# A change to a kernel

A Trainium2 kernel in raw Bass. Each change is traced through the code before it is run; then its result is given, and at the end why.

## The inputs

From the reference program:

~~~python
D_MODEL = 1024
BATCH = 1
SEQ = 1024
DEPTH = 1
DEC_BATCH = 8
DEC_SEQ = 4
PAST_LEN = 512
PAGE_SIZE = 128
CONV_W = D_MODEL // 4
POOL_W = D_MODEL // 4
N_HEADS = 8
HEAD_DIM = (D_MODEL - CONV_W - POOL_W) // N_HEADS
NSA_W = N_HEADS * HEAD_DIM
KV_HEADS = 2
GQA_GROUP = N_HEADS // KV_HEADS
KV_W = KV_HEADS * HEAD_DIM
CONV_WIDTH = 31
CONV_BUF = CONV_WIDTH - 1
POOL_WINDOWS = (2, 4, 8, 16)
POOL_GROUP_W = POOL_W // len(POOL_WINDOWS)
POOL_BUF = max(POOL_WINDOWS) - 1
CMP_STRIDE = 16
CMP_BLOCK = 2 * CMP_STRIDE
SLC_BLOCK = 64
SLC_TOPK = 16
WINDOW = 512
Q_BLOCK = 128
NUM_BUCKETS = 32
MAX_DISTANCE = 128
D_FF = -(-(8 * D_MODEL) // (3 * 256)) * 256
EPS = 1e-6
NEG = -1e30
FORCE = 1e4
OFF_POOL = 2 * CONV_W
OFF_Q = OFF_POOL + POOL_W
OFF_KV = OFF_Q + NSA_W
OFF_GATE = OFF_KV + 6 * KV_W
IN_W = OFF_GATE + 3 * N_HEADS
kernel_name = 'hybrid_conv_pool_nsa_decoder_step'
~~~

The reference program's inputs, by name, type and shape:

~~~text
x_prompt: float32 [1, 1024, 1024]
x_sample: float32 [8, 4, 1024]
cache_cmp_kv: float32 [1, 40, 128, 2, 2, 64]
cache_slc_kv: float32 [1, 40, 128, 2, 2, 64]
cache_win_kv: float32 [1, 8, 512, 2, 2, 64]
state_conv: float32 [1, 8, 30, 256]
state_pool: float32 [1, 8, 15, 256]
page_table: int32 [8, 4]
rel_bias: float32 [32, 8]
norm1: float32 [1, 1024]
w_in: float32 [1, 1024, 2072]
conv_dw: float32 [1, 31, 256]
conv_b: float32 [1, 256]
conv_ln_g: float32 [1, 256]
conv_ln_b: float32 [1, 256]
pool_w: float32 [1, 4, 64, 64]
pool_scale: float32 [1, 256]
cmp_pe_k: float32 [1, 32, 64]
cmp_wk: float32 [1, 32, 64, 64]
cmp_pe_v: float32 [1, 32, 64]
cmp_wv: float32 [1, 32, 64, 64]
w_out: float32 [1, 1024, 1024]
norm2: float32 [1, 1024]
w_gu: float32 [1, 1024, 5632]
w_down: float32 [1, 2816, 1024]
final_norm: float32 [1024]
~~~

## The kernel

This version passes the check below. Parts that the changes do not touch are left out, as marked.

~~~python
import math
from contextlib import ExitStack
import numpy as np
import concourse.bass as bass
from concourse import mybir
F32 = mybir.dt.float32
F32R = mybir.dt.float32r
I32 = mybir.dt.int32
ALU = mybir.AluOpType
ACT = mybir.ActivationFunctionType
AX = mybir.AxisListType.X
P = 128
D = 1024
T = 1024
NB, NS = 8, 4
TS = NB * NS
TT = T + TS
NT = T // P
KD = D // P
PAST, PAGE = 512, 128
NPG = PAST // PAGE
CONV_W, POOL_W, NH, HD, KVH = 256, 256, 8, 64, 2
GQ = NH // KVH
# ... lines 24 to 30 left out
KF = DFF // P
# ... lines 32 to 42 left out
FT = 2
NF = KF // FT
# ... lines 45 to 99 left out
def tile_rows(i):
    return P if i < NT else TS
SJOBS = [(G, br) for G in range(2) for br in range(3)]
NSJ = len(SJOBS)
# ... lines 104 to 109 left out
GROUPS = [(i, g, br) for i in range(NT) for g in range(KVH) for br in (1, 2, 0)]
NG = len(GROUPS)
# ... lines 112 to 125 left out
    places, last, at = [], [0] * 4, 0
# ... lines 127 to 149 left out
            keys += [("P", j, k) for k in range(len(s_groups(j)))]
# ... lines 151 to 160 left out
def build(nc, A, out):
    ctx = ExitStack()
    with ctx:
        def sem(name):
            return ctx.enter_context(nc.semaphore(name))
        def sb(name, shape, at=ctx, dt=F32):
            return at.enter_context(nc.sbuf_tensor(name, shape, dt))
# ... lines 168 to 171 left out
        bank = [t[:, 512 * k:512 * k + 512] for t in (psA, psB, psC, psD) for k in range(2)]
# ... lines 173 to 175 left out
        featT = sb("featT", [P, KD, TT])
        gB = sb("gB", [P, D])
# ... lines 178 to 180 left out
        stat, ms, rstd = small[:, 2:11], small[:, 11:20], small[:, 20:29]
# ... lines 182 to 206 left out
        yc = ring[:, 3 * TT:5 * TT].rearrange("p (c t) -> p c t", c=2)
        kvw = sb("kvw", [P, KD, KVG], early)
        dT = sb("dT", [P, 2, TT], early)
# ... lines 210 to 215 left out
        newcols = sb("newcols", [P, 4, TS], early)
        yflat = ybuf[:, :, :].rearrange("p c n -> p (c n)")
        xn = [yflat[:, 0:D], yflat[:, D:2 * D]]
        sig = pl[:, 0, 0:TT]
        sqjunk = pl[:, 1, 0:D]
# ... lines 221 to 236 left out
        behind = (5 * TT + KD * KVG + 2 * TT + 2 * P) - (8 * NPG * 256 + NPT * 512 + 2 * (KC_N - 1) + 3 * P + 24 * P)
# ... lines 238 to 242 left out
        WP = (64, T, 5 * P)
        wide = sb("wide", [P, 2, GQ, WP[1]], late2)
        narrow = sb("narrow", [P, 2 * GQ * (WP[2] + WP[0])], late2)
# ... lines 246 to 249 left out
        def prob(n, r):
# ... lines 251 to 253 left out
            at = (0 if br == 2 else 2 * GQ * WP[2]) + (GQ * k + r) * WP[br]
            return narrow[:, at:at + WP[br]]
        def p_scores(n, r):
            b = PLACES[GQ * n + r][0]
            return scores[b // 2][:, 512 * (b % 2):]
        def page_slot(pj, b):
            return pages[:, 4 * pj + b] if pj < 2 else \
                wide[:, pj - 2, b, :].rearrange("p (n c) -> p n c", n=NPG)
# ... lines 262 to 273 stand in the diff
        xn2 = sb("xn2", [P, 2, D], back0)
        back0.close()
        aH = sb("aH", [P, 2, FT, TT], dt=F32R)
        aL = sb("aL", [P, 2, FT, TT], dt=F32R)
        yT = featT
        yo = [xflat for xflat in (hid[:, :, :].rearrange("p a b -> p (a b)")[:, 0:D],
                                  wraw[:, 0].rearrange("p k n -> p (k n)"))]
        aH_sq = yT[:, 0, 0:D]
        sqb = wraw[:, 1].rearrange("p k n -> p (k n)")
        scratch = nc.dram_tensor("bias_scratch", [NH, P, BAND], F32, kind="Internal")
        names = (
# ... lines 285 to 289 left out
            "mix_done pool_mm newcols_done last_turn last_ev stores pzero "
            "late_zero turn_fill turn_drain page_in0 page_in1 page_in2 page_in3 cmpw_in0 cmpw_in1 cmpw_in2 cmpw_used cmp_mm pos_done cmp_ev posr_in "
            "gate_mm gate_ev qbd_done score_mm score_in exp_done probT_used keys_used out_done rec_done scaled o_ev "
            "x2_in mixH_done mixL_done raw_in0 raw_in1 wH_done wL_done unit_mm back_ev back_turn x_add "
            "sq3 ms3 rstd3 xn3 turn3 evac3a evac3d silu_done hid_done aH_done aL_done y_add gain2_in gain3_in "
# ... lines 295 to 299 left out
        lnchunks = [(0, 512), (512, 512), (T, TS)]
# ... lines 301 to 303 left out
        def ext_cols(t, c, at, w, start, ext, lo):
            parts = []
            if at < T:
                n = min(w, T - at)
                parts.append((0, n, t[:, c, start + at:start + at + n]))
            if at + w > T:
                parts.append((T - at, w, smp(t[:, c, :], start + T, ext, lo, NS)))
            return parts
        def half(w, par):
            return (w - par) // 2 if isinstance(w, int) else (w - par) // 2
# ... lines 314 to 329 left out
        def _(sp):
            sp.dma_start(cpk[:, :], A["c_pack"]).then_inc(s["const_in"], 16)
            sp.dma_start(distt, A["c_dist"]).then_inc(s["table_in"], 16)
            sp.dma_start(rbias[0:32, :], A["rel_bias"]).then_inc(s["table_in"], 16)
            for t in range(NS):
                sp.dma_start(rbias4[32 * t:32 * t + 32, :], A["rel_bias"]).then_inc(s["table_in"], 16)
            sp.dma_start(gB[:, :], A["norm1"].to_broadcast([P, D])).then_inc(s["gain_in"], 16)
            def load_x(dst, i):
                n = tile_rows(i)
                src = A["x_prompt"][0, P * i:P * i + P, :] if i < NT else A["x_sample"].rearrange("b t d -> (b t) d")
                return sp.dma_start(dst[0:n, :], src)
# ... lines 341 to 351 left out
            for i in range(2):
                load_x(xring[:, i], i).then_inc(s[f"x_in{i}"], 16)
# ... lines 354 to 356 left out
            sp.dma_start(stin[0:120, 2, :], A["state_pool"][0].rearrange("b t c -> (b t) c")).then_inc(s["state_in"], 16)
# ... lines 358 to 360 left out
            with nc.allow_non_contiguous_dma(reason="per-channel vectors"):
                for t, name in ((convb, "conv_b"), (lng, "conv_ln_g"), (lnb, "conv_ln_b"), (pscale, "pool_scale")):
                    sp.dma_start(t, A[name][0].rearrange("(c p) -> p c", p=P)).then_inc(s["chan_in"], 16)
# ... lines 364 to 366 left out
            for i in range(2, NT + 1):
                sp.wait_ge(s["xn_done"], i - 1)
                load_x(xring[:, i % 2], i).then_inc(s[f"x_in{i % 2}"], 16)
            sp.dma_start(kvw[:, :, :], w_in[:, :, OFF_KV:]).then_inc(s["kvw_in"], 16)
            sp.wait_ge(s["pzero"], 1)
            for g in range(4):
                r = slice(HD * (g % 2), HD * (g % 2) + HD)
                sp.dma_start(poolbd[r, g // 2, r], A["pool_w"][0, g]).then_inc(s["poolw_in"], 16)
            sp.dma_start(tri[:, :], A["c_tri"]).then_inc(s["tri_in"], 16)
# ... lines 376 to 378 left out
            sp.dma_start(posr[:, 0, 0:HD], A["cmp_pe_k"][0]).then_inc(s["posr_in"], 16)
            sp.dma_start(posr[:, 0, HD:P], A["cmp_pe_k"][0]).then_inc(s["posr_in"], 16)
            sp.dma_start(posr[:, 1, 0:HD], A["cmp_pe_v"][0]).then_inc(s["posr_in"], 16)
            sp.dma_start(posr[:, 1, HD:P], A["cmp_pe_v"][0]).then_inc(s["posr_in"], 16)
            page = []
            for m in range(3, NZ):
                load_z(m)
                for b in range(len(page), min(NB, 2 * (m - 2))):
                    page.append([sp.value_load(A["page_table"][b:b + 1, n:n + 1], min_val=0, max_val=NPHYS - 1)
                                 for n in range(NPG)])
            for b in range(NB):
# ... lines 390 to 394 left out
                for n in range(NPG):
                    sp.dma_start(pages[:, b, n, :], A["cache_cmp_kv"][0].rearrange("f p a g d -> f p (a g d)")[
                        bass.ds(page[b][n], 1), :, :].rearrange("f p n -> (f p) n")).then_inc(cpage[b], 16)
            sp.wait_ge(s["late_zero"], 2)
            def load_cmpw(q):
# ... lines 400 to 402 left out
                w = A["cmp_wv" if kv else "cmp_wk"][0, l0:l0 + 8].rearrange("l d e -> d l e")
# ... lines 404 to 406 left out
            def load_pages(pj):
# ... lines 408 to 410 left out
                for b in range(4):
# ... lines 412 to 414 left out
                    if br == 1:
                        for n in range(NPG):
                            sp.dma_start(slot[:, n, :], A["cache_slc_kv"][0].rearrange("f p a g d -> f p (a g d)")[
                                bass.ds(page[4 * G + b][n], 1), :, :].rearrange("f p n -> (f p) n")).then_inc(s[f"page_in{pj}"], 16)
                    else:
                        sp.dma_start(slot[:, :, :], A["cache_win_kv"][0, 4 * G + b].rearrange(
                            "(n p) a g d -> p n (a g d)", p=PAGE)).then_inc(s[f"page_in{pj}"], 16)
            for q in range(3):
                load_cmpw(q)
            load_pages(0)
            for q in range(3, 8):
# ... lines 426 to 441 stand in the diff
                             ).then_inc(s[f"raw_in{m % 2}"], 16)
                for g in range(KVH):
                    rows = 512 + GQ * HD * g
                    sp.dma_start(slot[HD * g:HD * g + HD, 4:8, :], A["w_out"][0, rows:rows + GQ * HD, cols].rearrange(
                        "(r d) n -> d r n", d=HD)).then_inc(s[f"raw_in{m % 2}"], 16)
            w_gu = A["w_gu"][0].rearrange("(k p) n -> p k n", p=P)
            w_dn = A["w_down"][0].rearrange("(k p) n -> p k n", p=P)
            def load_gu(f, w):
                for x in range(2 * FT):
                    c = (x % 2) * DFF + P * (x // 2)
                    sp.dma_start(raw(w + x, x % 2), w_gu[:, :, bass.ds(f * (FT * P) + c, P)]).then_inc(s[f"raw_in{x % 2}"], 48)
            def load_dn(f, w):
                for m in range(KD):
                    sp.dma_start(raw(w + m, m % 2)[:, 0:FT, :], w_dn[:, bass.ds(f * FT, FT), P * m:P * m + P]
                                 ).then_inc(s[f"raw_in{m % 2}"], 48)
            ffn_order(sp, load_gu, load_dn)
            sp.wait_ge(s["xn3"], NT + 1)
            sp.dma_start(gB[:, :], A["final_norm"][None, :].to_broadcast([P, D])).then_inc(s["gain3_in"], 16)
            for i in range(NT + 1):
                sp.wait_ge(s["y_done"], i + 1)
                n = tile_rows(i)
# ... lines 463 to 466 left out
            sp.wait_ge(s["stores"], 16 * STORES)
            sp.wait_ge(s["last_out"], 16 * LASTS)
        @block.tensor
        def _(pe):
# ... lines 471 to 489 left out
            mm.then_inc(s["state_turn"], 1)
            pe.wait_ge(s["table_ev"], 2)
            pe.wait_ge(s["fvec_ev"], 1)
            def turn_norm(xs, done, filled, eva, evd):
# ... lines 494 to 504 stand in the diff
            pe.wait_ge(s["evac_xa"], NT + 1)
            pe.wait_ge(s["evac_xd"], NT + 1)
            for m in range(NZ):
                pe.wait_ge(s[f"w_in{m % 3}"], 32 * (m // 3 + 1))
# ... lines 509 to 514 left out
                for n, (at, w) in enumerate(chunks):
                    for k in range(KD):
                        mm = pe.matmul(bank[3 * (m % 2) + n][:, 0:w], wring[:, m % 3, k, :], featT[:, k, at:at + w],
                                       start=(k == 0), stop=(k == KD - 1))
                mm.then_inc(s["z_mm"], 1)
                if m == 7:
                    pe.wait_ge(s["state_ev"], 2)
                    pe.wait_ge(s["newcols_done"], 1)
                    for c in range(2):
                        turn_tile(bank[6][0:30, P * c:P * c + P], glu[:, c, T:CB + T], P)
                        turn_tile(bank[6][0:15, 256 + P * c:256 + P * c + P], uex[:, c, T:PB + T], P)
                    for c in range(2):
                        turn_tile(bank[7][0:TS, P * c:P * c + P], newcols[:, c, :], P)
                        mm = turn_tile(bank[7][0:TS, 256 + P * c:256 + P * c + P], newcols[:, 2 + c, :], P)
# ... lines 529 to 552 left out
            for i in range(NT + 1):
                n = tile_rows(i)
                if i >= 2:
                    pe.wait_ge(s["kv_ev"], i - 1)
                for hf in range(2):
                    for k in range(KD):
                        mm = pe.matmul(bank[2 * (i % 2) + hf][0:n, 0:hk], featT[:, k, P * i:P * i + n],
# ... lines 560 to 613 left out
            def score(j):
                i, br = SJOBS[j]
                sc = scores[j % 2]
                if j >= 2:
                    pe.wait_ge(s["exp_done"], j - 1)
# ... lines 619 to 656 left out
            def turn_out(o):
                pe.wait_ge(s["out_done"], 1 + o)
                turn(("o", o), [(0, P, osmp[o])])
            pend = []
            for j in range(-2, NSJ):
                if j + 2 < NSJ:
# ... lines 663 to 665 left out
                pe.wait_ge(s["exp_done"], j + 1)
# ... lines 667 to 675 left out
            def p_score(n, r):
                i, g, br = GROUPS[n]
                pe.wait_ge(s["exp_done"], NSJ + PLACES[GQ * n + r][1])
# ... lines 679 to 685 left out
            def p_values(n, x):
# ... lines 687 to 689 left out
                if x == 0 and br == 1 and g == 0 and i >= 2:
                    pe.wait_ge(s["o_ev"], i - 1)
# ... lines 692 to 700 left out
            for scored, tiles in steps():
                if scored:
                    p_score(*scored)
                for n, x in tiles:
                    if x == 0:
                        pe.wait_ge(s["scaled"], GQ * (n + 1))
                    c, m = g_tiles(n)[x]
                    turn(("t", n, x), [(P * r, P, prob(n, r)[:, c:c + m]) for r in range(GQ)])
                    if pend:
# ... lines 710 to 720 stand in the diff
                mm.then_inc(s["unit_mm"], 1)
            def turn_back(u0, srcT, m):
                for q in range(3):
                    u = u0 + q
                    if u >= 2:
                        pe.wait_ge(s["x_add"], u - 1)
                    for x in range(3):
                        i = 3 * q + x
                        n = tile_rows(i)
                        mm = turn_tile(bank[6 + q0[0] % 2][0:n, P * x:P * x + P], srcT[:, P * i:P * i + n], P)
# ... lines 731 to 742 stand in the diff
            turn_norm([xn2[:, 0, :], xn2[:, 1, :]], "xn3", "turn3", "evac3a", "evac3d")
            pe.wait_ge(s["evac3d"], NT + 1)
            def gu(f, w):
                for x in range(2 * FT):
                    F = f * FT + x // 2
                    if x % 2 == 0:
                        free = lambda n: pe.wait_ge(s["silu_done"], F * 3 + (n - 2)) if x == 2 else before(f, 6, n)
                    else:
                        free = lambda n: pe.wait_ge(s["hid_done"], F * 3 + (n - 2)) if x == 3 else before(f, 7, n)
                    unit(w + x, x % 2, KD, fH, fL, free)
            def before(f, m, n):
                if isinstance(f, int) and f == 0:
                    return
                if isinstance(f, int) and f == 1:
                    pe.wait_ge(s["silu_done" if m == 6 else "hid_done"], 3 * (FT - 1) + n + 1)
                else:
                    pe.wait_ge(s["y_add"], ((f - 2) * KD + m) * 3 + (n + 2))
            def dn(f, w):
                last = not isinstance(f, int) or f < NF - 1
                pe.wait_ge(s["aL_done"], (f + 1) * (3 * FT))
                par = dn_par[0] % 2
                dn_par[0] += 1
                for m in range(KD):
                    if m >= 2 or not last:
                        D_ = f * KD + (m - 2)
                        free = lambda n: pe.wait_ge(s["y_add"], D_ * 3 + (n + 2))
                    else:
# ... lines 770 to 780 stand in the diff
                n = tile_rows(i)
                sc_.wait_ge(s[f"x_in{i % 2}"], 16 * (i // 2 + 1))
                if i >= 1:
                    sc_.wait_ge(s["sq_done"], i)
                sc_.activation(sqjunk[0:n, :], xring[0:n, i % 2, :], ACT.Square, accum_out=stat[0:n, i:i + 1]
                               ).then_inc(s["sq_done"], 1)
# ... lines 787 to 796 stand in the diff
                    continue
                sc_.wait_ge(s["z_mm"], m + 1)
                if m == 2:
                    sc_.wait_ge(s["glu_done"], 1)
                for n, (at, w) in enumerate(chunks):
# ... lines 802 to 804 left out
                    elif m < len(ZTILES):
                        for lo, hi, dst in ext_cols(uex, m - 4, at, w, PB, UE, PB):
# ... lines 807 to 809 left out
                            op = sc_.copy(dst, srcap)
# ... lines 811 to 813 left out
                if m == 8:
                    sc_.wait_ge(s["last_turn"], 1)
                    sc_.wait_ge(s["state_turn"], 1)
                    sc_.copy(lastT[0:30, 0, :], bank[6][0:30, 0:256])
                    sc_.copy(lastT[0:15, 1, :], bank[6][0:15, 256:512])
                    sc_.copy(lastT[:, 2:4, :], bank[7][0:TS, :].rearrange("p (k n) -> p k n", k=2)).then_inc(s["last_ev"], 1)
            hk = KVG // 2
            nturn = [0]
            def drain(key, copies):
# ... lines 823 to 826 left out
                for dst, srcfn in copies:
                    op = sc_.copy(dst, srcfn(bank[4 + u % 2]))
# ... lines 829 to 832 left out
            for i in range(NT + 1):
                n = tile_rows(i)
                sc_.wait_ge(s["kv_mm"], i + 1)
                for hf in range(2):
                    op = sc_.copy(kvtok[0:n, i, hk * hf:hk * hf + hk], bank[2 * (i % 2) + hf][0:n, 0:hk])
                op.then_inc(s["kv_ev"], 1)
                if i == 1:
                    sc_.wait_ge(s["yc_done"], 1)
                    for c in range(2):
                        op = sc_.activation(ysq[:, c, :], yc[:, c, :], ACT.Square)
# ... lines 843 to 869 left out
            sc_.activation(kvtok[0:TS, NT, KVC:KVG], kvtok[0:TS, NT, KVC:KVG], ACT.Sigmoid).then_inc(s["gates_done"], 1)
            for w in range(2):
                drain(("knew", w), [(knewT[:, w, :], lambda b: b[:, 0:TS])])
            for ty in range(4):
                for hf in range(2):
                    dst = (ckT[:, NB * PAST:], cvT[:, NB * PAST:], kslcT, kwinT)[ty]
                    drain(("kT", ty, hf), [(dst[:, 512 * hf:512 * hf + 512], lambda b: b)])
# ... lines 877 to 896 left out
            def expo(j):
# ... lines 898 to 901 left out
                sc_.activation(sprob[j % 2][:, 0:s_width(j)], scores[j % 2][:, 0:s_width(j)], ACT.Exp,
                               bias=nmax[:, j % 4:j % 4 + 1], accum_out=sums[G][:, br:br + 1]).then_inc(s["exp_done"], 1)
            def drain_out(o):
                copies = []
                for g in range(KVH):
                    gp = slice(HD * g, HD * g + HD)
                    dst = featT[gp, 4:8, T + 16 * o:T + 16 * o + 16].rearrange("p r (b t) -> p b r t", t=NS)
                    copies.append((dst, lambda b, gp=gp, g=g: b[gp, 0:P].rearrange(
                        "p (b g r t) -> p b g r t", b=4, g=KVH, r=GQ)[:, :, g]))
                drain(("o", o), copies)
            for j in range(-2, NSJ):
                if j + 2 < NSJ and SJOBS[j + 2][1] > 0:
# ... lines 914 to 918 left out
                for k in range(len(s_groups(j))):
                    drain_prob(j, k)
                    if k == 0 and j + 1 < NSJ:
# ... lines 922 to 925 left out
            def p_exp(n, r):
                job = NSJ + GQ * n + r
# ... lines 928 to 934 left out
                elif r == 0:
                    sc_.wait_ge(s["out_done"], 2)
                sc_.activation(prob(n, r)[:, 0:w], p_scores(n, r)[:, 0:w], ACT.Exp,
                               bias=nmax[:, job % 4:job % 4 + 1], accum_out=sums[n % 2][:, r:r + 1]).then_inc(s["exp_done"], 1)
            def out_tile(i):
                last = [k for k in PUNIT if k[0] == "t" and GROUPS[k[1]][0] == i][-1]
# ... lines 941 to 946 stand in the diff
                    p_exp(*late_exp)
                late_exp = scored
                for n, x in tiles:
                    i = GROUPS[n][0]
# ... lines 951 to 996 stand in the diff
                gu_par[0] += 1
                for x in range(2 * FT):
                    F = f * FT + x // 2
                    nxt_dn = x == 2 * FT - 1 and not (isinstance(f, int) and f == 0)
                    round_w(w + (x + 1), (x + 1) % 2, FT if nxt_dn else KD)
                    sc_.wait_ge(s["unit_mm"], w + (x + 1))
                    for n in range(3):
                        if x % 2 == 0:
                            if not (isinstance(f, int) and f == 0 and x == 0):
                                sc_.wait_ge(s["aL_done"], F * 3 + (n - 2))
                            sc_.activation(hid[:, n, :], bank[n][:, 0:NCH], ACT.Silu).then_inc(s["silu_done"], 1)
                        else:
                            sc_.wait_ge(s["hid_done"], F * 3 + (n + 1))
                            at, cw = chunks[n]
                            sc_.copy(aH[:, par, x // 2, at:at + cw], hid[:, n, :]).then_inc(s["aH_done"], 1)
            def dn(f, w):
                for m in range(KD):
                    if m < KD - 1:
                        round_w(w + (m + 1), (m + 1) % 2, FT)
                    elif not isinstance(f, int) or f < NF - 3 + 1:
                        round_w(w + KD, 0, KD)
                    elif f < NF - 1:
# ... lines 1019 to 1025 stand in the diff
            def link(op):
                chain[0] += 1
                op.then_inc(s["dve"], 1)
                dve.wait_ge(s["dve"], chain[0])
            dve.memset(mhalf, -0.5)
# ... lines 1031 to 1046 left out
            for c in range(2):
                for k in range(2):
                    dst = smp(glu[:, c, :], CB + T, GE, 0, CB)[:, 4 * k:4 * k + 4]
                    q = 120 * (2 * k + c)
                    op = dve.tensor_copy(dst, bank[6][:, q:q + 120].rearrange("p (b t) -> p b t", t=CB))
            op.then_inc(s["state_ev"], 1)
            for c in range(2):
                op = dve.tensor_copy(smp(uex[:, c, :], PB + T, UE, 0, PB), bank[7][:, 120 * c:120 * c + 120].rearrange(
# ... lines 1055 to 1074 stand in the diff
                        if i == 0:
                            dve.wait_ge(s[gain], 16)
                        free(i)
                        dve.scalar_tensor_tensor(out=outs[i % 2][0:n, :], in0=xs(i)[0:n, :], scalar=rstd[0:n, i:i + 1],
                                                 in1=gB[0:n, :], op0=ALU.mult, op1=ALU.mult).then_inc(s[xn_], 1)
# ... lines 1080 to 1108 left out
            for n, (at, w) in enumerate(lnchunks):
                for c in range(2):
                    y, b, o = ybuf[:, c, at:at + w], bank[4 + n][:, 0:w], yc[:, c, at:at + w]
                    if at == T:
                        y = smp(ybuf[:, c, :], CB + T, GE, 0, NS)
                        b, o = (v.rearrange("p (b t) -> p b t", t=NS) for v in (b, o))
                    op = dve.tensor_tensor(o, y, b, ALU.subtract)
# ... lines 1116 to 1120 left out
            for c in range(2):
                dve.wait_ge(s["pairsum"], c + 1)
                for hp in range(2):
# ... lines 1124 to 1126 left out
                    dve.scalar_tensor_tensor(out=dT[r, c, 0:T], in0=S[:, PB:PB + T], scalar=cpk[r, C_IW + c:C_IW + c + 1],
                                             in1=uex[r, c, PB:PB + T], op0=ALU.mult, op1=ALU.subtract)
# ... lines 1129 to 1152 left out
            def biased_max(job, sc, w, adds):
# ... lines 1154 to 1158 left out
                if job >= 4:
                    dve.wait_ge(s["exp_done"], job - 3)
# ... lines 1161 to 1171 left out
            def finish(G):
                su, rc, o, dst = sums[G][:, 0:3], rec[G][:, 0:3], bank[6 + G], osmp[G]
                dve.wait_ge(s["exp_done"], 3 * G + 3)
# ... lines 1175 to 1179 left out
                dve.scalar_tensor_tensor(out=dst, in0=o[:, 2 * P:3 * P], scalar=rc[:, 2:3], in1=dst, op0=ALU.mult,
                                         op1=ALU.add).then_inc(s["out_done"], 1)
            for j in range(-2, NSJ):
                if j + 2 < NSJ:
# ... lines 1184 to 1187 left out
            def p_biased_max(n, r):
                i, g, br = GROUPS[n]
                w, h = g_width(n), GQ * g + r
# ... lines 1191 to 1198 left out
                biased_max(NSJ + GQ * n + r, p_scores(n, r), w, adds)
            def scale(n, r):
                i, g, br = GROUPS[n]
                rc = rec[n % 2]
                if r == 0:
                    dve.wait_ge(s["exp_done"], NSJ + GQ * (n + 1))
# ... lines 1205 to 1207 left out
                    c = KVC + NH * br + GQ * g
                    link2(dve.tensor_tensor(rc, rc, kvtok[:, i, c:c + GQ], ALU.mult))
                w = g_width(n)
                p = prob(n, r)[:, 0:w]
                dve.tensor_scalar(p, p, rc[:, r:r + 1], None, ALU.mult).then_inc(s["scaled"], 1)
# ... lines 1213 to 1219 stand in the diff
                if scored and n >= 1:
# ... lines 1221 to 1230 stand in the diff
                    dve.wait_ge(s["back_turn"], u0 + q + 1)
                    b = bank[6 + (u0 + q) % 2].rearrange("p (x n) -> p x n", n=P)
                    k = 3 if q < 2 else 2
                    x = xt[:, 3 * q:3 * q + k, cols]
                    op = dve.tensor_tensor(x, x, b[:, 0:k], ALU.add)
                    if q == 2:
                        op = dve.tensor_tensor(xt[0:TS, NT, cols], xt[0:TS, NT, cols], b[0:TS, 2], ALU.add)
                    op.then_inc(s["x_add"], 1)
            for k in range(KD):
# ... lines 1240 to 1251 stand in the diff
            dve.wait_ge(s["x_add"], 3 * KD)
            def rest_norm(i):
                n = tile_rows(i)
# ... lines 1255 to 1261 stand in the diff
                 "gain2_in", 0, lambda i: dve.wait_ge(s["turn3"], i - 1) if i >= 2 else None)
            def gu(f, w):
                par = gu_par[0] % 2
                gu_par[0] += 1
                for x in range(2 * FT):
                    F = f * FT + x // 2
                    nxt_dn = x == 2 * FT - 1 and not (isinstance(f, int) and f == 0)
                    rest_w(w + (x + 1), (x + 1) % 2, FT if nxt_dn else KD)
                    if x % 2 == 0:
                        continue
                    dve.wait_ge(s["unit_mm"], w + (x + 1))
                    for y in range(4):
# ... lines 1274 to 1277 left out
                        if y >= 1:
# ... lines 1279 to 1281 left out
                            dve.tensor_tensor(aL[:, par, x // 2, at:at + cw], hid[:, n, :],
                                              aH[:, par, x // 2, at:at + cw].bitcast(F32), ALU.subtract).then_inc(s["aL_done"], 1)
            def dn(f, w):
                for m in range(KD):
                    if m < KD - 1:
                        rest_w(w + (m + 1), (m + 1) % 2, FT)
                    elif not isinstance(f, int) or f < NF - 3 + 1:
                        rest_w(w + KD, 0, KD)
                    elif f < NF - 1:
                        rest_w(w + KD, 0, FT)
                    dve.wait_ge(s["unit_mm"], w + (m + 1))
                    dve.wait_ge(s["y_add"], (f * KD + m) * 3 + 1)
# ... lines 1294 to 1303 stand in the diff
        @block.gpsimd
        def _(pool):
            nst = [0]
            def store(dst, src_):
                nst[0] += 1
                pool.dma_start(dst, src_).then_inc(s["stores"], 16)
# ... lines 1310 to 1323 left out
            pool.dma_start(scratch.ap(), fvec[:, None, :].to_broadcast([NH, P, BAND])).then_inc(s["fvec_out"], 16)
            def rstds(ms_, rs_, base):
                pool.wait_ge(s["prep"], 1)
                for i in range(NT + 1):
                    n = tile_rows(i)
                    pool.wait_ge(s[ms_], base + i + 1)
                    pool.tensor_tensor(rstd[0:n, i:i + 1], ms[0:n, i:i + 1], mhalf[0:n, :], ALU.pow).then_inc(s[rs_], 1)
            rstds("ms_done", "rstd_done", 0)
            store(out["new_win_sample"][:, 0:WINDOW - NS], A["cache_win_kv"][0].rearrange("b t a g d -> b t (a g d)")[:, NS:])
            store(out["new_conv_sample"][:, 0:CB - NS], A["state_conv"][0][:, NS:])
            store(out["new_pool_sample"][:, 0:PB - NS], A["state_pool"][0][:, NS:])
# ... lines 1335 to 1338 left out
            for c in range(2):
                for k, src_ in ((c, smp(glu[:, c, :], CB + T, GE, CB, NS)), (2 + c, smp(uex[:, c, :], PB + T, UE, PB, NS))):
# ... lines 1341 to 1388 left out
            pool.wait_ge(s["mixL_done"], KD)
            pool.wait_ge(s["sq3"], NT + 1)
            pool.memset(yT[:, :, :], 0.0).then_inc(s["y_add"], 1)
            rstds("ms3", "rstd3", NT + 1)
STORES = 3 + 4 + 1 + NB
# ... lines 1394 to 1407 left out
def kernel(**inputs):
# ... lines 1409 to 1413 left out
    feed, A = {}, {}
    for n, a in arrays.items():
        feed[f"in_{n}"] = a
        A[n] = nc.dram_tensor(f"in_{n}", a.shape, mybir.dt.from_np(a.dtype), kind="ExternalInput").ap()
# ... lines 1418 to 1421 left out
~~~

## The check

Each version is built for the chip and then run in the instruction-level simulator with its race detector on. The run must end, and the outputs must be finite and agree with the reference within bounds. A version can fail by a data race, a semaphore race, a deadlock, NaN or inf, wrong values, a read of memory that it has not written, or a refusal by the build. The simulator fills memory that was never written with NaN and refuses most reads of bytes that still belong to an earlier tile.

## Change 1, to the kernel above

~~~diff
--- before.py
+++ after.py
@@ -262,12 +262,12 @@
         late2.close()
         late.close()
         mid.close()
-        xt = sb("xt", [P, NT + 1, D])
         fH = sb("fH", [P, KD, TT], dt=F32R)
         fL = sb("fL", [P, KD, TT], dt=F32R)
         wraw = sb("wraw", [P, 2, KD, P])
         wH = sb("wH", [P, 2, KD, P], dt=F32R)
         wL = sb("wL", [P, 2, KD, P], dt=F32R)
+        xt = sb("xt", [P, NT + 1, D])
         hid = sb("hid", [P, 3, NCH])
         back0 = ExitStack()
         backT = sb("backT", [P, 2, TT], back0)
@@ -426,16 +426,17 @@
                 load_cmpw(q)
             for pj in range(1, 4):
                 load_pages(pj)
-            sp.wait_ge(s["o_ev"], NT)
-            sp.wait_ge(s["stores"], 16 * STORES)
-            for i in range(NT + 1):
-                load_x(xt[:, i, :], i).then_inc(s["x2_in"], 16)
-            sp.dma_start(gB[:, :], A["norm2"].to_broadcast([P, D])).then_inc(s["gain2_in"], 16)
+            sp.wait_ge(s["out_done"], 2)
             def raw(w, par):
                 if not (isinstance(w, int) and w < 2):
                     sp.wait_ge(s["wL_done"], w - 1)
                 return wraw[:, par]
             for m in range(KD):
+                if m == 2:
+                    sp.wait_ge(s["o_ev"], NT)
+                    for i in range(NT + 1):
+                        load_x(xt[:, i, :], i).then_inc(s["x2_in"], 16)
+                    sp.dma_start(gB[:, :], A["norm2"].to_broadcast([P, D])).then_inc(s["gain2_in"], 16)
                 slot = raw(m, m % 2)
                 cols = slice(P * m, P * m + P)
                 sp.dma_start(slot[:, 0:4, :], A["w_out"][0, 0:512, cols].rearrange("(k p) n -> p k n", p=P)
@@ -494,11 +495,11 @@
                 for i in range(NT + 1):
                     n = tile_rows(i)
                     pe.wait_ge(s[done], i + 1)
-                    if i >= 2:
-                        pe.wait_ge(s[eva], i - 1)
-                        pe.wait_ge(s[evd], i - 1)
+                    if i >= 3:
+                        pe.wait_ge(s[eva], i - 2)
+                        pe.wait_ge(s[evd], i - 2)
                     for k in range(KD):
-                        b = bank[2 * (i % 2) + k // 4]
+                        b = bank[2 * (i % 3) + k // 4]
                         mm = turn_tile(b[:, P * (k % 4):P * (k % 4) + n], xs[i % 2][0:n, P * k:P * k + P], n)
                     mm.then_inc(s[filled], 1)
             turn_norm(xn, "xn_done", "turn_x", "evac_xa", "evac_xd")
@@ -710,11 +711,12 @@
                         p_values(*pend.pop())
                     pend.append((n, x))
             p_values(*pend.pop())
-            def unit(w, par, nk, mH, mL, free):
+            def unit(w, par, nk, mH, mL, free, ready=lambda n, k: None):
                 pe.wait_ge(s["wL_done"], w + 1)
                 for n, (at, cw) in enumerate(chunks):
                     free(n)
                     for k in range(nk):
+                        ready(n, k)
                         for wt, mv in ((wH, mH), (wH, mL), (wL, mH)):
                             mm = pe.matmul(bank[3 * par + n][:, 0:cw], wt[:, par, k, :], mv[:, k, at:at + cw],
                                            start=(k == 0 and mv is mH and wt is wH), stop=(k == nk - 1 and wt is wL))
@@ -731,12 +733,11 @@
                     q0[0] += 1
                     mm.then_inc(s["back_turn"], 1)
             q0 = [0]
-            pe.wait_ge(s["o_ev"], NT)
-            pe.wait_ge(s["mixH_done"], KD)
-            pe.wait_ge(s["mixL_done"], KD)
+            pe.wait_ge(s["exp_done"], NSJ + GQ * NG)
             for m in range(KD + 1):
                 if m < KD:
-                    unit(m, m % 2, KD, fH, fL, lambda n: pe.wait_ge(s["back_ev"], m - 1) if m >= 2 and n == 0 else None)
+                    unit(m, m % 2, KD, fH, fL, lambda n: pe.wait_ge(s["back_ev"], m - 1) if m >= 2 and n == 0 else None,
+                         lambda n, k: pe.wait_ge(s["mixL_done"], k + 1) if m == n == 0 else None)
                 if m >= 1:
                     pe.wait_ge(s["back_ev"], m)
                     turn_back(3 * (m - 1), backT[:, (m - 1) % 2, :], m - 1)
@@ -770,11 +771,14 @@
                         F = f * FT + (2 * FT - 1)
                         free = lambda n: pe.wait_ge(s["silu_done" if m == 0 else "hid_done"], F * 3 + (n + 1))
                     unit(w + m, m % 2, FT, aH[:, par], aL[:, par], free)
+                    if isinstance(f, int) and f == NF - 1 and m >= 1:
+                        turn_y(m - 1)
+            def turn_y(m):
+                pe.wait_ge(s["y_add"], 3 * (KD * (NF - 1) + m + 1) + 1)
+                turn_back(3 * (KD + m), yT[:, m, :], m)
             dn_par = [0]
             ffn_order(pe, gu, dn)
-            for m in range(KD):
-                pe.wait_ge(s["y_add"], 3 * (KD * (NF - 1) + m + 1) + 1)
-                turn_back(3 * (KD + m), yT[:, m, :], m)
+            turn_y(KD - 1)
         @block.scalar
         def _(sc_):
             for i in range(NT + 1):
@@ -787,10 +791,10 @@
                 if i >= 1:
                     p = i - 1
                     sc_.wait_ge(s["turn_x"], p + 1)
-                    sc_.copy(featT[:, 0:4, P * p:P * p + P], bank[2 * (p % 2)].rearrange("p (k t) -> p k t", k=4)
+                    sc_.copy(featT[:, 0:4, P * p:P * p + P], bank[2 * (p % 3)].rearrange("p (k t) -> p k t", k=4)
                              ).then_inc(s["evac_xa"], 1)
             sc_.wait_ge(s["turn_x"], NT + 1)
-            sc_.copy(featT[:, 0:4, T:TT], bank[2 * (NT % 2)].rearrange("p (k t) -> p k t", k=4)[:, :, 0:TS]
+            sc_.copy(featT[:, 0:4, T:TT], bank[2 * (NT % 3)].rearrange("p (k t) -> p k t", k=4)[:, :, 0:TS]
                      ).then_inc(s["evac_xa"], 1)
             for m in range(NZ):
                 if m in (1, 3):
@@ -941,6 +945,11 @@
                 sc_.wait_ge(s["probT_used"], PUNIT[last] + 1)
                 sc_.copy(featT[:, 4:8, P * i:P * i + P], bank[6 + i % 2].rearrange("p (r t) -> p r t", r=GQ)
                          ).then_inc(s["o_ev"], 1)
+            def round_w(w, par, nk):
+                sc_.wait_ge(s[f"raw_in{par}"], half(w, par) * 48 + 48)
+                if not (isinstance(w, int) and w < 2):
+                    sc_.wait_ge(s["unit_mm"], w - 1)
+                sc_.copy(wH[:, par, 0:nk, :], wraw[:, par, 0:nk, :]).then_inc(s["wH_done"], 1)
             late_exp, done_tile = None, 0
             for scored, tiles in steps():
                 if late_exp:
@@ -951,46 +960,45 @@
                     if i > done_tile and (x >= 1 or n != 6 * i):
                         out_tile(done_tile)
                         done_tile += 1
+                        if done_tile == NT - 1:
+                            for w in range(2):
+                                round_w(w, w, KD)
                     pu = PUNIT[("t", n, x)]
                     m = g_tiles(n)[x][1]
                     sc_.wait_ge(s["probT_used"], pu - NPT + 1)
                     drain(("t", n, x), [(probT[pu % NPT][0:m, :], lambda b: b[0:m, :])])
             out_tile(NT - 1)
-            def round_w(w, par, nk):
-                sc_.wait_ge(s[f"raw_in{par}"], half(w, par) * 48 + 48)
-                if not (isinstance(w, int) and w < 2):
-                    sc_.wait_ge(s["unit_mm"], w - 1)
-                sc_.copy(wH[:, par, 0:nk, :], wraw[:, par, 0:nk, :]).then_inc(s["wH_done"], 1)
-            def squares(base):
-                sc_.wait_ge(s["x_add"], 3 * KD * base)
-                for i in range(NT + 1):
-                    n = tile_rows(i)
-                    at = (NT + 1) * (base - 1) + i
-                    if at:
-                        sc_.wait_ge(s["sq3"], at)
-                    sc_.activation(sqb2[base - 1][0:n, :], xt[0:n, i, :], ACT.Square, accum_out=stat[0:n, i:i + 1]
-                                   ).then_inc(s["sq3"], 1)
+            def square(base, i):
+                n = tile_rows(i)
+                at = (NT + 1) * (base - 1) + i
+                if at:
+                    sc_.wait_ge(s["sq3"], at)
+                sc_.activation(sqb2[base - 1][0:n, :], xt[0:n, i, :], ACT.Square, accum_out=stat[0:n, i:i + 1]
+                               ).then_inc(s["sq3"], 1)
             sqb2 = [aH_sq, sqb]
             sc_.wait_ge(s["stores"], 16 * STORES)
             for k in range(KD):
                 sc_.copy(fH[:, k, :], featT[:, k, :]).then_inc(s["mixH_done"], 1)
-                if k == 0:
-                    round_w(0, 0, KD)
             for m in range(KD):
-                round_w(m + 1, (m + 1) % 2, KD)
+                if m >= 1:
+                    round_w(m + 1, (m + 1) % 2, KD)
                 sc_.wait_ge(s["unit_mm"], m + 1)
                 if m >= 2:
                     sc_.wait_ge(s["back_turn"], 3 * (m - 1))
                 for n, (at, w) in enumerate(chunks):
                     op = sc_.copy(backT[:, m % 2, at:at + w], bank[3 * (m % 2) + n][:, 0:w])
                 op.then_inc(s["back_ev"], 1)
-            squares(1)
+            sc_.wait_ge(s["x_add"], 3 * KD)
+            square(1, 0)
+            square(1, 1)
             for i in range(NT + 1):
                 n = tile_rows(i)
+                if i + 2 <= NT:
+                    square(1, i + 2)
                 sc_.wait_ge(s["turn3"], i + 1)
                 for hf in range(2):
                     op = sc_.copy(fH[:, 4 * hf:4 * hf + 4, P * i:P * i + n],
-                                  bank[2 * (i % 2) + hf].rearrange("p (k t) -> p k t", k=4)[:, :, 0:n])
+                                  bank[2 * (i % 3) + hf].rearrange("p (k t) -> p k t", k=4)[:, :, 0:n])
                 op.then_inc(s["evac3a"], 1)
             def gu(f, w):
                 par = gu_par[0] % 2
@@ -1019,7 +1027,9 @@
                         round_w(w + KD, 0, FT)
             gu_par = [0]
             ffn_order(sc_, gu, dn)
-            squares(2)
+            sc_.wait_ge(s["x_add"], 6 * KD)
+            for i in range(NT + 1):
+                square(2, i)
         @block.vector
         def _(dve):
             chain = [0]
@@ -1055,20 +1065,20 @@
                     "p (b t) -> p b t", t=PB))
             op.then_inc(s["state_ev"], 1)
             def norm(xs, outs, sq_, ms_, rs_, xn_, filled, evd, gain, base, free):
-                for i in range(NT + 2):
+                for i in range(NT + 3):
                     n = tile_rows(i)
                     if i <= NT:
                         dve.wait_ge(s[sq_], base + i + 1)
                         dve.tensor_scalar(ms[0:n, i:i + 1], stat[0:n, i:i + 1], 1.0 / D, EPS, ALU.mult, ALU.add
                                           ).then_inc(s[ms_], 1)
-                    if i >= 1 and filled:
-                        p, n1 = i - 1, tile_rows(i - 1)
+                    if i >= 2 and filled:
+                        p, n1 = i - 2, tile_rows(i - 2)
                         dve.wait_ge(s[filled], p + 1)
                         if callable(evd):
                             evd(p)
                         else:
                             dve.tensor_copy(featT[:, 4:8, P * p:P * p + n1],
-                                            bank[2 * (p % 2) + 1].rearrange("p (k t) -> p k t", k=4)[:, :, 0:n1]
+                                            bank[2 * (p % 3) + 1].rearrange("p (k t) -> p k t", k=4)[:, :, 0:n1]
                                             ).then_inc(s[evd], 1)
                     if i <= NT:
                         dve.wait_ge(s[rs_], base + i + 1)
@@ -1213,7 +1223,14 @@
             def link2(op):
                 op.then_inc(s["dve"], 1)
                 dve.wait_ge(s["dve"], chain[0])
+            def rest_w(w, par, nk):
+                dve.wait_ge(s["wH_done"], w + 1)
+                dve.tensor_tensor(wL[:, par, 0:nk, :], wraw[:, par, 0:nk, :], wH[:, par, 0:nk, :].bitcast(F32), ALU.subtract
+                                  ).then_inc(s["wL_done"], 1)
             for scored, _ in steps():
+                if scored == (NG - 1, 0):
+                    for w in range(2):
+                        rest_w(w, w, KD)
                 if scored:
                     p_biased_max(*scored)
                     n, r = scored
@@ -1221,10 +1238,6 @@
                     scale(n - 1, r)
             for r in range(GQ):
                 scale(NG - 1, r)
-            def rest_w(w, par, nk):
-                dve.wait_ge(s["wH_done"], w + 1)
-                dve.tensor_tensor(wL[:, par, 0:nk, :], wraw[:, par, 0:nk, :], wH[:, par, 0:nk, :].bitcast(F32), ALU.subtract
-                                  ).then_inc(s["wL_done"], 1)
             def add_back(u0, m, par):
                 cols = slice(P * m, P * m + P)
                 for q in range(3):
@@ -1240,12 +1253,10 @@
                 dve.wait_ge(s["mixH_done"], k + 1)
                 dve.tensor_tensor(fL[:, k, :], featT[:, k, :], fH[:, k, :].bitcast(F32), ALU.subtract
                                   ).then_inc(s["mixL_done"], 1)
-                if k == 0:
-                    rest_w(0, 0, KD)
             dve.wait_ge(s["x2_in"], 16 * (NT + 1))
             for m in range(KD + 1):
                 rest_w_at = m + 1
-                if m < KD:
+                if 1 <= m < KD:
                     rest_w(rest_w_at, rest_w_at % 2, KD)
                 if m >= 1:
                     add_back(3 * (m - 1), m - 1, 0)
@@ -1255,7 +1266,7 @@
                 dve.wait_ge(s["evac3a"], i + 1)
                 for hf in range(2):
                     o = (slice(None), slice(4 * hf, 4 * hf + 4), slice(P * i, P * i + n))
-                    op = dve.tensor_tensor(fL[o], bank[2 * (i % 2) + hf].rearrange("p (k t) -> p k t", k=4)[:, :, 0:n],
+                    op = dve.tensor_tensor(fL[o], bank[2 * (i % 3) + hf].rearrange("p (k t) -> p k t", k=4)[:, :, 0:n],
                                            fH[o].bitcast(F32), ALU.subtract)
                 op.then_inc(s["evac3d"], 1)
             norm(lambda i: xt[:, i, :], [xn2[:, 0, :], xn2[:, 1, :]], "sq3", "ms3", "rstd3", "xn3", "turn3", rest_norm,
@@ -1294,10 +1305,11 @@
                     for n, (at, cw) in enumerate(chunks):
                         y = yT[:, m, at:at + cw]
                         dve.tensor_tensor(y, y, bank[3 * (m % 2) + n][:, 0:cw], ALU.add).then_inc(s["y_add"], 1)
+                    if isinstance(f, int) and f == NF - 1 and m >= 1:
+                        add_back(3 * (KD + m - 1), m - 1, 0)
             gu_par = [0]
             ffn_order(dve, gu, dn)
-            for m in range(KD):
-                add_back(3 * (KD + m), m, 0)
+            add_back(3 * (2 * KD - 1), KD - 1, 0)
             dve.wait_ge(s["x_add"], 6 * KD)
             norm(lambda i: xt[:, i, :], yo, "sq3", "ms3", "rstd3", "y_done", None, None, "gain3_in", NT + 1,
                  lambda i: dve.wait_ge(s[f"y_out{i % 2}"], 16 * (i // 2)) if i >= 2 else None)
~~~

### Trace

1. The diff, hunk by hunk.
- xt moves behind fH, fL, wraw, wH, wL.
- SP: raw weight loads m=0,1 start at out_done 2. x2_in and gain2_in loads go before m=2, after o_ev NT. The wait on stores is dropped.
- turn_norm: banks 2*(i%3)+k//4, waits i-2 for i>=3.
- unit: new ready hook. Mix units wait for exp_done and a graded mixL_done; the o_ev and whole mixH/mixL waits go.
- turn_y joins the last dn on PE.
- Scalar: i%3 evacuation, round_w(0), round_w(1) inside the steps loop, squares split.
- DVE: norm lags by two, rest_w(0), rest_w(1) before group NG-1, add_back inside the last dn, rest_norm uses i%3.

2. Three-deep turning, semaphores. For i=3, banks 0,1 were tile 0's and the waits are evac 1, which is tile 0. For i=8, banks 4,5 were tile 5's and the waits are 6, again exact. In the first norm scalar reads bank 2*(p%3) and DVE 2*(p%3)+1, so there they never share one. The tail is 2*(8%3)=4, matching PE. DVE range(NT+3) gives p=i-2 up to 8, so nine evacuations occur. At i=9,10 no statistic is touched because of `if i <= NT`.

3. Does the DVE lag deadlock? At i=2 DVE waits filled 1 before making xn 2. PE turn 0 needs only xn 0. At i=8 DVE waits filled 7. PE turn 6 needs evac 4, which DVE gave at i=5. No cycle. xn slots are guarded by free(i) in the printed second norm (turn3 >= i-1). The first norm's call is left out.

4. Banks 4,5 are new to turn_norm. Before the first use, PE waits table_ev 2 and fvec_ev 1, and state turns sit in banks 6,7. After it, z matmuls wait evac_xa and evac_xd 9. In the second use the preceding units 6 and 7 hold banks 0-2 and 3-5, and PE waits back_ev 8 before the last turn_back. Those banks are empty.

5. Second norm on scalar. Squares 0,1 run, then square i+2 before turn3 i+1. DVE at i=2 wants sq3 3 and then filled 1; scalar gives square 2 before waiting turn3 1, and PE turns tile 0 after xn3 1. Then evac3a 1 releases DVE. At i=7, `i + 2 <= NT` is false, and nine squares are already done. The junk output is yT[:,0]; mixL of slice 0 was done before x_add 24, and the pool memset waits sq3 9. This closes.

6. Early weights. SP issues m=0 and m=1 once out_done is 2, each adding 48 to its raw_in. round_w(0,0) and round_w(1,1) wait for 48. At m=2 SP waits o_ev 8, then raw(2) waits wL_done 1. Do scalar and DVE meet? Scalar rounds after out_tile(6), at group 42 with x>=1 or group 43. DVE wants wH_done 2 before biased_max of (47,0). Tile 43 needs scaled 176, made while (44,r) is scored. steps() is left out, but the printed scale(n-1,r) rule lets those tiles run before 47, and out_tile(6) needs only PE values of groups up to 41. SP's two loads need nothing from either beyond out_done 2. Nothing printed closes a cycle.

7. Later weights. Scalar m=0 skips, m=1 rounds w=2 after unit_mm 1, m=7 rounds w=8. DVE does rest 2 at m=1 and rest 8 at m=7. w=1 is made once, in the loop. Counts of wH_done and wL_done remain w+1. wL[par] is rewritten only after wH_done w+1, which followed unit_mm w-1.

8. Which memory do early wraw, wH, wL land in? fH and fL take 8*1056*4 = 33792 B each, so wraw starts at 67584 B from the base and the three end at 92160 B. The span is 24576 B. pages is 8*4*256*4 = 32768 B and dies once the sample part is over, which out_done 2 marks: PE has turned every page by then. Whether the span lies in pages depends on left-out declarations. The move of xt behind the weights fits such a placement. wide, narrow and probT stay live until the prompt part ends; no printed line puts them below 92160 B.

9. xt now covers 92160 to 129024 B. Loads into it wait o_ev 8. The last out copy follows the last values matmul, which follows all scales, exps and drains; so the prompt buffers are dead. Are stores still reading from there? Pool DMA reads are no longer waited on by SP before xt. The stores seen are DRAM to DRAM; the rest and their places are left out. Scalar still has `sc_.wait_ge(s["stores"], 16 * STORES)` before fH, covering the low part, with fL ordered behind mixH_done. A residual doubt stays for xt.

10. PE without o_ev. Unit 0 writes banks 0-2 and unit 1 banks 3-5. exp_done NSJ+GQ*NG is the full total, so no score is pending, and DVE's maxima precede the exps. Banks 4,5: the last values matmuls needed their drained probT. Banks 6,7: turn_back follows back_ev 1, issued by scalar after out_tile(7) and the fH copies; the Trainium skill's PSUM page says ScalarE's queue is strict FIFO. Slice k of fH and fL: mixL_done k+1 follows mixH_done k+1, and unit 0, n=0 waits for each k, so n=1,2 and later units are covered.

11. Last dn. After unit m, PE waits y_add 3*(KD*(NF-1)+m)+1 for slice m-1: memset plus its three chunks, given by DVE at trip m-1. First turn u=24 wants x_add 23, present. At m=1, u=26 wants x_add 25: DVE has passed unit_mm of m=1, added y, and is in add_back 24, waiting only back_turn 25, which PE gave. Bank 6+q0%2 continues from 24, matching u%2. DVE then asks unit_mm for m=2 after its three adds; PE reaches that unit after its third turn. Slice 7 comes after the loop on both sides with u0=45. turn_y is bound before ffn_order runs. xt columns were last read by norm, before the FFN. square(2) waits x_add 48.

12. Forecast. No count or bank fails. The riskiest new access is the early weight write (wraw, wH, wL) during prompt attention, closed by out_done 2 if its bytes are the dead pages; next is xt against stores. Both rest on left-out declarations, and the printed lines point to a pass.

Verdict before the run: it passes the check (chance of passing: 75 in 100).

### Result

The version failed with a data race.

~~~text
RaceCondition: Single-core race (core 0)
READ(featT) without proper synchronization with prior op WRITE(featT) which is Activation instruction #497, but this READ is only synchronized with Activation instructions through #496.
Prior Instruction I-8654 : ACT TensorCopy wait:S[probT_used]>=158 out=[dt.float32@featT_set+5120:[[8448, 128], [1056, 4], [1, 128]]] in=[dt.float32@psD_set+512:[[1024, 128], [1, 512]]]  update:S[o_ev]++1
Current Instruction I-8660 : ACT TensorCopy out=[dt.float32r@fH_set+4224:[[8448, 128], [1, 1056]]] in=[dt.float32@featT_set+4224:[[8448, 128], [1, 1056]]]  update:S[mixH_done]++1
~~~

## Trying a fix

ScalarE instruction I-8660 reads `featT` from element 4224, which is 4*1056: the `fH` copy at k=4. Prior I-8654 wrote from 5120 = 4224 + 7*128: `out_tile(7)`, whose `o_ev` increment is not waited on by that queue. Queue order does not prove the write complete. Before the change, `round_w(0, 0, KD)` after k=0 waited for `raw_in0`, and SP issued that load only after `o_ev` NT. The change moved both the load and the rounding earlier, so slices 4 to 7 lost the indirect wait. Scalar must wait for `o_ev` NT itself. It goes before k=0, since `fH` now starts at the base of memory likely used by prompt attention. `mixH_done` and `mixL_done` then carry the order to VectorE and TensorE, which need no further wait.

~~~diff
--- before.py
+++ after.py
@@ -977,4 +977,5 @@
                                ).then_inc(s["sq3"], 1)
             sqb2 = [aH_sq, sqb]
+            sc_.wait_ge(s["o_ev"], NT)
             sc_.wait_ge(s["stores"], 16 * STORES)
             for k in range(KD):
~~~

`out_tile` raises `o_ev` once per prompt tile, eight in all, before this wait, so it can be met and cannot deadlock. Every `fH` copy then follows the completed `featT` writes, and `fL` and unit 0 follow through `mixH_done` and `mixL_done`. No count or space changes. The remaining risk is a hidden fault in the new placement: early weights over live bytes, or `xt` loaded while a store still reads there. Those declarations are left out, but a pass is likelier. Chance of passing: 85 in 100.

The patched version passed the check.

The pass confirms that the missing `o_ev` wait was the fault and that the patch cures it; the patched version was not run on a chip. "Scalar must wait for `o_ev` NT itself" is too strong: `x2_in`, loaded after it, would carry the order. Placement before k=0 rested on a guess at left-out memory. Since `out_tile` writes `featT[:, 4:8]`, a wait at k=4 suffices for this fault.

## Why change 1 failed

The rule behind the check's message is that a read of what an earlier compute instruction on the same engine wrote needs a wait that implies that write's completion, or an explicit drain. Before the change, the `raw_in0` wait inside `round_w` gave it.

For a chip the case stays unclear. The Trainium skill's VectorE page reports stale same-engine reads, removed by one intervening DVE op; here four ScalarE copies intervene.

The trace in hindsight. Step 10 went wrong. It checked "Slice k of fH and fL", the outputs, and never asked who completes `featT` before `fH[:, 4]` reads it. Its use of "ScalarE's queue is strict FIFO" for banks 6 and 7 is a different case: PE waits on `back_ev` 1, the completion of a later ScalarE copy, whereas the mix copy waited on no completion at or after the o copy. The patched version orders those banks a second way, through `o_ev` and then `mixL_done`.

Step 9 used the wait on `stores` only for store sources in the low part; that wait says nothing about `featT`, and no step asked what does. Steps 6 and 7 traced the moved `round_w` calls only for counts and deadlock, and missed that the old wait of `round_w(0, 0, KD)` carried SP's `o_ev` wait back to the scalar engine. The printed `-` lines `sp.wait_ge(s["o_ev"], NT)` and `if k == 0:` with `round_w(0, 0, KD)`, read with `out_tile`, showed it. Step 12's "No count or bank fails" left out memory reads on the same engine, so its "the printed lines point to a pass" was false.

Step 9's doubt about `xt` against stores is not removed by the patch, which leaves SP without that wait, yet the patched version passed the check, so the race detector found no such race. Where the stores read from is in left-out lines.

To carry over. When a change starts a DMA earlier or moves a wait on it, list what that wait ordered indirectly, including an engine's own earlier writes, and find a completion wait for each later read of them.
